# Two-layer mixer combining RWKV, convolution, windowed attention and latent attention

A Trainium2 kernel in Tile, and a series of changes to it. Each change is traced through the code, then its result is given.

Each of the two layers normalises its input, projects it with split high and low matmuls, runs four branches and merges them. The RWKV branch handles four pairs p in a loop; each pair's 768 positions form `NCH` = 12 chunks of 64, walked two at a time in both directions by `rwkv_chunk`. For each pair `rwkv_gram` builds masked products `G`, `rwkv_inverse` and `rwkv_factors` turn them into triangular factors in `self.TM`, and `chunk_front` and `chunk_back` apply the products and factors, carry the state `st["M"]` and collect readouts in `st["o"]`, which `rwkv_post` normalises and stores. Work for pair p + 1 is interleaved with the chunks of pair p. The framework orders accesses to a tile as the code writes them and hands out slots per tag, while independent ready work may move.

## The inputs

The reference program's inputs, by name, type and shape:

~~~text
x: float32 [1, 512, 1024]
c: float32 [1, 1024]
ctx: float32 [1, 256, 1024]
c_ctx: float32 [1024]
norm_w: float32 [2, 1024]
ada_w: float32 [2, 1024, 3072]
ada_b: float32 [2, 3072]
w_in: float32 [2, 1024, 10016]
rwkv_mu: float32 [2, 1664]
rwkv_w0: float32 [2, 2, 512]
rwkv_w_up: float32 [2, 2, 64, 512]
rwkv_a0: float32 [2, 2, 512]
rwkv_a_up: float32 [2, 2, 64, 512]
rwkv_k_k: float32 [2, 512]
rwkv_k_a: float32 [2, 512]
rwkv_r_k: float32 [2, 8, 64]
rwkv_gn_w: float32 [2, 512]
rwkv_gn_b: float32 [2, 512]
conv_w: float32 [2, 31, 512]
conv_b: float32 [2, 512]
conv_ln_w: float32 [2, 512]
conv_ln_b: float32 [2, 512]
attn_sink: float32 [2, 8]
mla_q_norm: float32 [2, 256]
mla_q_up: float32 [2, 256, 768]
mla_kv_norm: float32 [2, 128]
mla_kv_up: float32 [2, 128, 1024]
w_branch: float32 [2, 4, 512, 1024]
w_out: float32 [2, 1024, 1024]
final_norm_w: float32 [1024]
~~~

## The kernel

This version passes the check below. Parts that the changes do not touch are left out, as marked.

~~~python
import math
from contextlib import ExitStack
import numpy as np
import concourse.bass as bass
import concourse.tile as tile
from concourse import mybir
F32 = mybir.dt.float32
F32R = mybir.dt.float32r
BF16 = mybir.dt.bfloat16
AF = mybir.ActivationFunctionType
ALU = mybir.AluOpType
AX = mybir.AxisListType
PSUM = bass.MemoryType.PSUM
DRAM = bass.MemoryType.DRAM
D = 1024
KT = 8
TC, TX = 256, 512
TT_ = TC + TX
NL = 2
SEG_C, SEG_X = (0, TC), (TC, TT_)
C0 = math.exp(-0.5)
NCH = TT_ // 64
NCC = TC // 64
GT, GC, NG = 256, 4, 3
TILES = {}
def _tile_columns():
    cols = []
    def add(name, lst):
        TILES[name] = len(cols)
        cols.append(list(lst) + [-1] * (128 - len(lst)))
# ... lines 31 to 62 left out
def branch_rows(b, i):
    if b == 2:
        return list(range(64 * i, 64 * i + 64)) + list(range(64 * (4 + i), 64 * (4 + i) + 64))
    return list(range(128 * i, 128 * i + 128))
COLS = _tile_columns()
NT = len(COLS)
PAR = {}
def _par_layout():
    off = 0
    for name, n in (("nw", 8), ("adab", 24), ("mu", 13), ("w0", 8), ("a0", 8), ("kk", 4), ("ka", 4),
                    ("rk", 4), ("gnw", 4), ("gnb", 4), ("cb", 4), ("clw", 4), ("clb", 4), ("qn", 2),
                    ("kvn", 1), ("sink", 8), ("cw", 124), ("fnw", 8)):
        PAR[name] = (off, n)
        off += n
    return off
NPAR = _par_layout()
CST = {}
def _constants():
# ... lines 81 to 83 left out
    def add(name, a):
        nonlocal off
        CST[name] = (off, a.shape[1])
        parts.append(a.astype(f))
        off += a.shape[1]
# ... lines 89 to 92 left out
    add("mask", np.tile(np.concatenate([strict, incl], 1), (2, 1)))
    add("blk", np.kron(np.eye(2), np.ones((64, 64))))
    add("ones", np.ones((128, 128)))
    add("eye2", np.tile(np.eye(64), (2, 1)))
    add("scan", np.tile((np.arange(GT) % 64 != 0).astype(f)[None], (128, 1)))
    add("sel", (np.arange(128)[:, None] % 32 == np.arange(2)[None, :]).astype(f))
    return np.concatenate(parts, 1)
CONST = _constants()
NCONST = CONST.shape[1]
def _rope_tables():
# ... lines 103 to 125 left out
    return np.concatenate([np.tile(c, (2, 1)), np.tile(s, (2, 1)), m, rot, lo, hi], 1).astype(f)
ROPE = _rope_tables()
def pack(inp):
    f = np.float32
    A = {k: np.asarray(v) for k, v in inp.items()}
# ... lines 131 to 151 left out
    def put(name, a):
        o, n = PAR[name]
        par[:, :, o:o + n] = a.reshape(NL, n, 128).transpose(0, 2, 1)
# ... lines 155 to 169 left out
class Net:
    def __init__(self, es, tc, a, out, taps=None):
        self.es, self.tc, self.nc, self.a, self.out = es, tc, tc.nc, a, out
        self.taps = taps or {}
        self.uid = 0
        nc = self.nc
        self.cp = es.enter_context(tc.tile_pool(name="const", bufs=1))
        self.hp = es.enter_context(tc.tile_pool(name="hx", bufs=KT))
        self.wp = es.enter_context(tc.tile_pool(name="w", bufs=2))
        self.ps = es.enter_context(tc.tile_pool(name="ps", bufs=1, space=PSUM))
        self.dr = es.enter_context(tc.tile_pool(name="dr", bufs=1, space=DRAM))
        self.cst = self.cp.tile([128, NCONST], F32, name="cst")
        nc.sync.dma_start(self.cst, a["cst"])
    def n(self, s):
        self.uid += 1
        return f"{s}_{self.uid}"
    def c(self, name):
        o, n = CST[name]
        return self.cst[:, o:o + n]
    def pm(self, name, i=0, n=1):
        o, _ = PAR[name]
        return self.par[:, o + i:o + i + n]
    def pd(self, n=512):
        return self.ps.tile([128, n], F32, tag="d", name=self.n("d"), bufs=2)
    def pD(self, n):
        return self.psum("D", [128, 512], 4)[:, :n]
    def psum(self, tag, shape, bufs):
        return self.pp.tile(shape, F32, tag=tag, name=self.n(tag), bufs=bufs)
    def pA(self, shape):
        return self.psum("A", shape, 3)
    def pB(self, shape):
        return self.psum("B", shape, 1)
    def pE(self, shape):
        return self.psum("E", shape, 1)
    def pS(self):
        return self.psum("S", [128, 1024], 2)
    def pT(self, shape):
        return self.psum("T", shape, 1)
    def tap(self, name, ap):
        if name in self.taps:
            self.nc.sync.dma_start(self.taps[name], ap)
    def split_w(self, src, n=1024, pool=None, bufs=3):
# ... lines 212 to 214 left out
        for o in range(0, n, 512):
            raw = self.wp.tile([128, 512], F32, tag="raw", name=self.n("raw"), bufs=3)
            hi = pool.tile([128, 512], F32R, tag="wh", name=self.n("wh"), bufs=bufs)
            lo = pool.tile([128, 512], F32R, tag="wl", name=self.n("wl"), bufs=bufs)
# ... lines 219 to 224 left out
    def mm3(self, ps, wh, wl, xh, xl, first, last):
        mm = self.nc.tensor.matmul
        mm(ps, lhsT=wh, rhs=xh, start=first, stop=False)
        mm(ps, lhsT=wh, rhs=xl, start=False, stop=False)
        mm(ps, lhsT=wl, rhs=xh, start=False, stop=last)
# ... lines 230 to 240 left out
    def proj(self, l, name, segs):
        if (name, segs) in self.begun:
            return self.begun.pop((name, segs))
        return self.dense(self.split_w(self.a["w_in"][l, TILES[name]]), self.hx, segs)
# ... lines 245 to 253 left out
    def silu_c(self, xp):
        nc, cp = self.nc, self.cp
        cT = xp.tile([128, 16], F32, name="cT")
        nc.sync.dma_start(cT, self.a["cT"])
        th = xp.tile([128, 16], F32, name="cth")
        nc.scalar.activation(th, cT, AF.Tanh, scale=0.5)
        nc.vector.tensor_scalar(out=th, in0=th, scalar1=0.5, scalar2=0.5, op0=ALU.mult, op1=ALU.add)
        self.sc = cp.tile([128, KT, 32], F32, name="silc")
# ... lines 262 to 264 left out
    def ada(self, pool, bufs, psum, l, fts, mod, par):
        nc = self.nc
        m = min(2, len(fts))
        for g in range(0, len(fts), m):
            bank = psum([128, 130 * m])
            ps, pm = bank[:, :128 * m], bank[:, 128 * m:]
            for x, ft in enumerate(fts[g:g + m]):
                for h in range(2):
                    raw = pool.tile([128, 512], F32, tag="araw", name=self.n("ada"), bufs=bufs)
# ... lines 274 to 277 left out
            s = pool.tile([128, 128 * m], F32, tag="adas", name=self.n("adas"), bufs=min(bufs, 2))
            nc.scalar.copy(s, ps)
            o, _ = PAR["adab"]
            for x, ft in enumerate(fts[g:g + m]):
                pmx = pm[:, 2 * x:2 * x + 2]
                nc.tensor.matmul(pmx, lhsT=s[:, 128 * x:128 * x + 128], rhs=self.c("sel"), start=True, stop=True)
            for x, ft in enumerate(fts[g:g + m]):
                nc.scalar.activation(mod[:, ft, :], pm[:, 2 * x:2 * x + 2], AF.Identity, bias=par[:, o + ft:o + ft + 1])
    def ada_later(self, n=1):
        for _ in range(min(n, len(self.later))):
            self.ada(self.gp, 1, self.pT, *self.later.pop(0))
    def layer_params(self, l):
        nc, cp = self.nc, self.cp
        par = cp.tile([128, NPAR], F32, tag="par", name=f"par{l}", bufs=2)
        nc.sync.dma_start(par, self.a["par"][l])
        mod = cp.tile([128, 24, 2], F32, tag="mod", name=f"mod{l}", bufs=2)
        return par, mod
    def derived(self):
        nc = self.nc
        d = self.cp.tile([128, 64], F32, tag="dpar", name=self.n("dpar"), bufs=1)
# ... lines 298 to 306 left out
    def rstd(self, out, ps, scale, eps):
        nc = self.nc
        nc.vector.tensor_scalar(out=out, in0=ps, scalar1=scale, scalar2=eps, op0=ALU.mult, op1=ALU.add)
        nc.scalar.activation(out, out, AF.Sqrt)
        for i in range(0, out.shape[-1], 128):
            nc.vector.reciprocal(out[:, i:i + 128], out[:, i:i + 128])
    def norm_mod(self, pool, xt, sums):
        nc = self.nc
        A = self.cp.tile([128, KT, 2], F32, tag="modA", name=self.n("modA"), bufs=1)
        self.hx = [(self.hp.tile([128, TT_], F32R, tag="hxh", name=self.n("hxh")),
                    self.hp.tile([128, TT_], F32R, tag="hxl", name=self.n("hxl"))) for k in range(KT)]
        for j, (s0, s1) in enumerate((SEG_C, SEG_X)):
            n = s1 - s0
            rs = pool.tile([128, n], F32, tag=f"rs{j}", name=self.n("rs"), bufs=1)
            self.rstd(rs, sums[j], 1.0 / D, 1e-6)
            for k in range(KT):
# ... lines 323 to 328 left out
                t = pool.tile([128, n], F32, tag=f"hxt{j}", name=self.n("hxt"), bufs=3)
# ... lines 330 to 334 left out
    def shift_mix(self, rp, ps, m, o):
        nc = self.nc
        n = o.shape[-1]
        f = rp.tile([128, TX + 2], F32, tag="f", name=self.n("f"), bufs=FB)
        nc.gpsimd.memset(f[:, 0:n + 2:n + 1], 0.0)
        nc.scalar.copy(f[:, 1:1 + n], ps)
        nc.gpsimd.tensor_tensor(out=o, in0=f[:, 0:n], in1=f[:, 2:2 + n], op=ALU.add)
        nc.scalar.activation(f[:, 1:1 + n], f[:, 1:1 + n], AF.Identity, scale=self.dp["mu1"][:, m:m + 1])
        nc.vector.scalar_tensor_tensor(out=o, in0=o, scalar=self.dp["muh"][:, m:m + 1],
                                       in1=f[:, 1:1 + n], op0=ALU.mult, op1=ALU.add)
    def rwkv(self, l, rp):
# ... lines 346 to 348 left out
        for tag, n, bufs in (("KB", 1024, 4), ("KR", 1024, 4), ("v2", 512, 4), ("KBt", 512, 2), ("VU", 512, 2),
                             ("X0", 256, 2), ("Xc", 128, 2), ("M", 128, 3), ("MD", 128, 2), ("o0", 256, 1),
                             ("o1", 512, 1), ("gsq", 256, 1), ("G", 1024, 7)):
            rp.tile([128, n], F32, tag=tag, name=self.n(tag), bufs=bufs)
        self.TM = rp.tile([128, 2 * NCH, 64], F32, tag="TM", name=self.n("TM"), bufs=1)
        right = ExitStack()
        self.rq = rq = right.enter_context(self.tc.tile_pool(name=f"q{l}", bufs=1, side="right", reuse_waits="tile"))
        wa = rq.tile([128, TT_], F32, tag="wa", name=self.n("wa"), bufs=1)
        self.rkv = {}
        def lora(segs):
            for ps, (s0, s1) in zip(self.proj(l, "wa", segs), segs):
                self.shift_mix(rp, ps, 12, wa[:, s0:s1])
                nc.scalar.activation(wa[0:64, s0:s1], wa[0:64, s0:s1], AF.Tanh)
        units = self.side_units(l, rp)
        def fill(n):
            for _ in range(min(n, len(units))):
                units.pop(0)()
# ... lines 366 to 377 left out
        self.rwkv_factors(st, *self.rwkv_inverse(rp, st))
        self.rwkv_proj(l, rp, 1)
        fill(FILL[0])
        for p in range(4):
            nxt = None
            if p < 3:
                nxt = self.rwkv_state(l, rp, p + 1)
                self.rwkv_prep(rp, 0, wa, nxt)
            for c in (0, 2, 4, 6):
                self.rwkv_chunk(rp, st, c)
            if nxt:
                for g in range(1, NG):
                    self.rwkv_prep(rp, g, wa, nxt)
            self.rwkv_chunk(rp, st, 8)
            if nxt:
                self.rwkv_gram(rp, nxt)
                diag = self.rwkv_inverse(rp, nxt)
            self.rwkv_chunk(rp, st, 10)
            if nxt:
                self.rwkv_factors(nxt, *diag)
# ... lines 398 to 400 left out
            self.rwkv_post(rp, p, st)
# ... lines 402 to 405 left out
            fill(FILL[p + 1])
            st = nxt
        fill(len(units))
    def rwkv_proj(self, l, rp, p, names="kvr", segs=(SEG_C, SEG_X)):
        nc = self.nc
        for nm in names:
            sg = (SEG_X,) if self.last and nm == "r" else segs
            if (nm, p) not in self.rkv:
                self.rkv[nm, p] = self.dr.tile([128, TT_], F32, tag=f"{nm}mix", name=self.n(f"{nm}mix"), bufs=4)
            for ps, (s0, s1) in zip(self.proj(l, f"{nm}{p}", sg), sg):
                t = self.stage(rp, s1 - s0)
                self.shift_mix(rp, ps, 4 * "rkv".index(nm) + p, t)
                nc.sync.dma_start(self.rkv[nm, p][:, s0:s1], t)
    def stage(self, rp, n):
        return rp.tile([128, TX], F32, tag="stg", name=self.n("stg"), bufs=STG)[:, :n]
    def rwkv_state(self, l, rp, p):
        nc = self.nc
        st = {"p": p, "KB": {}, "KR": {}, "v2": {}, "M": None, "o": {}, "c": None}
        st["wup"] = self.rq.tile([128, 2, 128], F32, tag="wup", name=self.n("wup"), bufs=1)
        nc.sync.dma_start(st["wup"], self.a["w_up"][l].rearrange("p (d c) -> p d c", d=2)[:, :, 128 * p:128 * p + 128])
        st["Dl"] = rp.tile([128, 2, NCH], F32, tag="Dl", name=self.n("Dl"), bufs=2)
        st["bon"] = self.dr.tile([128, TT_], F32, tag="bon", name=self.n("bon"), bufs=2)
        return st
    def rwkv_prep(self, rp, g, wa, st):
# ... lines 430 to 434 left out
        for x in ((0,) if g == 0 else (1, 2) if g == 1 else ()):
            st["KB"][x] = rp.tile([128, 2, GC, 2, 64], F32, tag="KB", name=self.n("KB"), bufs=4)
            st["KR"][x] = rp.tile([128, GC, 2, 2, 64], F32, tag="KR", name=self.n("KR"), bufs=4)
            st["v2"][x] = rp.tile([128, GC, 2, 64], F32, tag="v2", name=self.n("v2"), bufs=4)
        dest = (g, (0, 2, 1)[g])
        ch = lambda ap: ap.rearrange("p (c t) -> p c t", t=64)
        T = lambda nm, tag="tmp", bufs=4: self.rq.tile([128, GT], F32, tag=tag, name=self.n(nm), bufs=bufs)
        V, S, P = nc.vector, nc.scalar, nc.gpsimd
        col = lambda nm, i: self.pm(nm, i)
        dcol = lambda nm, i: self.dp[nm][:, i:i + 1]
        Dl = st["Dl"]
        k, v, r = T("k", "k", 1), T("v", "v", 1), T("r", "r", 1)
        nc.sync.dma_start(k, self.rkv["k", p][:, s0:s1])
# ... lines 448 to 450 left out
        P.tensor_copy(st["v2"][dest[0]][:, :, 1, :], ch(v))
        S.copy(st["v2"][dest[1]][:, :, 0, :], ch(v)[:, ::-1, ::-1])
        sq = T("sq")
        S.activation(sq, k, AF.Square, scale=col("kk", p))
        ps = self.pE([128, n])
        nc.tensor.matmul(ps, lhsT=self.c("blk"), rhs=sq, start=True, stop=True)
        kk = T("kk", "kk", 1)
        V.tensor_scalar(out=kk, in0=ps, scalar1=1e-24, scalar2=None, op0=ALU.max)
# ... lines 459 to 461 left out
        for d in range(2):
            rv = (lambda ap: ap) if d == 0 else (lambda ap: ap[:, ::-1])
            KB, KR, c0 = st["KB"][dest[d]], st["KR"][dest[d]], GC * dest[d]
            dc = 4 * d + p
            ps = self.pE([128, n])
            nc.tensor.matmul(ps, lhsT=st["wup"][64:128, d], rhs=wa[64:128, s0:s1],
                             start=True, stop=True)
            th = T("th", "th", 1)
            S.activation(th, ps, AF.Tanh, bias=dcol("a0h", dc), scale=0.5)
            kd = T("kd", "kd", 2)
            S.activation(kd, th, AF.Identity, bias=dcol("ka1", p), scale=dcol("kah", p))
            P.tensor_tensor(out=kd, in0=kd, in1=k, op=ALU.mult)
            kds.append(kd)
            V.scalar_tensor_tensor(out=th, in0=th, scalar=1.0, in1=kk, op0=ALU.add, op1=ALU.mult)
            ps = self.pE([128, n])
            nc.tensor.matmul(ps, lhsT=st["wup"][0:64, d], rhs=wa[0:64, s0:s1],
                             start=True, stop=True)
            lw = T("lw")
            S.activation(rv(lw), ps, AF.Tanh, bias=dcol("w0h", dc), scale=0.5)
            V.tensor_scalar(out=lw, in0=lw, scalar1=-0.5 * C0, scalar2=-0.5 * C0, op0=ALU.mult, op1=ALU.add)
            L = T("L")
            V.tensor_tensor_scan(out=L, data0=self.c("scan"), data1=lw, initial=0.0, op0=ALU.mult, op1=ALU.add)
            E = self.rq.tile([128, GC, 65], F32, tag="E", name=self.n("E"), bufs=1)
# ... lines 485 to 487 left out
            en = lw
            V.tensor_copy(Dl[:, d, c0:c0 + GC], E[:, :, 64])
            xk, xb = (1, 0) if d == 0 else (0, 1)
            V.scalar_tensor_tensor(out=KR[:, :, 0, d, :], in0=ch(rv(k)), scalar=col("kk", p), in1=E[:, :, 0:64],
                                   op0=ALU.mult, op1=ALU.mult)
            if readout:
                V.tensor_tensor(out=KR[:, :, 1, d, :], in0=ch(rv(r)), in1=E[:, :, 1:65], op=ALU.mult)
            V.tensor_tensor(out=KB[:, d, :, xk, :], in0=ch(rv(kd)), in1=ch(en), op=ALU.mult)
            V.scalar_tensor_tensor(out=KB[:, d, :, xb, :], in0=ch(rv(th)), scalar=0.5, in1=ch(en),
                                   op0=ALU.mult, op1=ALU.mult)
        if readout:
            P.tensor_tensor(out=kds[0], in0=kds[0], in1=kds[1], op=ALU.add)
            V.scalar_tensor_tensor(out=kds[0], in0=r, scalar=col("rk", p), in1=kds[0], op0=ALU.mult, op1=ALU.mult)
            ps = self.pE([128, n])
            nc.tensor.matmul(ps, lhsT=self.c("blk"), rhs=kds[0], start=True, stop=True)
            bv = T("bv")
            V.tensor_tensor(out=bv, in0=v, in1=ps, op=ALU.mult)
            nc.sync.dma_start(st["bon"][:, s0:s1], bv)
    def rwkv_gram(self, rp, st):
        nc = self.nc
        mask = self.c("mask")
        st["G"] = []
        for c in range(0, NCH, 2):
            x, cl = c // GC, c % GC
            KB, KR = st["KB"][x], st["KR"][x]
            w = 64 if (self.last and x == 0) else 128
            G = rp.tile([128, 2, 2, 2, 128], F32, tag="G", name=self.n("G"), bufs=NCH // 2 + 1)
            st["G"].append(G)
            pss = [self.pA([128, 2, 2, 128]) for j in range(2)]
            for i in range(2):
                for d in range(2):
                    for j in range(2):
                        rows = slice(64 * j, 64 * j + 64)
                        nc.tensor.matmul(pss[j][:, i, d, :w],
                                         lhsT=KB[rows, d, cl + i].rearrange("p a b -> p (a b)"),
                                         rhs=KR[rows, cl + i, 0:w // 64, d, :],
                                         start=True, stop=True)
            for j, ps in enumerate(pss):
                nc.vector.tensor_tensor(out=G[:, j, :, :, :w].rearrange("p i d w -> p (i d) w"),
                                        in0=ps[:, :, :, :w].rearrange("p i d w -> p (i d) w"),
                                        in1=mask[:, :w].unsqueeze(1).to_broadcast([128, 4, w]), op=ALU.mult)
    def rwkv_inverse(self, rp, st):
        nc = self.nc
        V, S, P = nc.vector, nc.scalar, nc.gpsimd
        Gs = st["G"]
        nb = 2 * NCH
        T = lambda nm, tag: self.rq.tile([128, 32, 32], F32, tag=tag, name=self.n(nm), bufs=1)
        AT, B, X = T("AT", "AT"), T("B", "B"), T("X", "X")
        P.memset(AT[:, :, nb:32], 0.0)
        for x, G in enumerate(Gs):
            for d in range(2):
                for h in range(2):
                    b = slice(64 * d + 32 * h, 64 * d + 32 * h + 32)
                    S.copy(AT[b, :, 4 * x:4 * x + 4].rearrange("p t q -> p q t"),
                           G.rearrange("p j i d t -> p (j i) d t")[b, :, d, 32 * h:32 * h + 32])
        flat = lambda t: t.rearrange("p a b -> p (a b)")
        V.transpose(out=flat(B), in_=flat(AT))
        P.memset(X, 0.0)
        P.memset(flat(X)[:, ::33], 1.0)
        tmp = self.rq.tile([128, 256], F32, tag="Xt", name=self.n("Xt"), bufs=1)
        for t in range(31, 0, -1):
            w = 32 - t
            tv = tmp[:, :t * w].rearrange("p (s c) -> p s c", c=w)
            V.tensor_tensor(out=tv, in0=B[:, t, 0:t].unsqueeze(2).to_broadcast([128, t, w]),
                            in1=X[:, t:t + 1, t:32].to_broadcast([128, t, w]), op=ALU.mult)
            V.tensor_tensor(out=X[:, 0:t, t:32], in0=X[:, 0:t, t:32], in1=tv, op=ALU.subtract)
        U, TA = T("U", "AT"), T("TA", "B")
        V.transpose(out=TA.rearrange("p q s -> p s q"), in_=X)
        V.transpose(out=U.rearrange("p q t -> p t q"), in_=X.rearrange("p s t -> p t s"))
        return U, TA
    def rwkv_factors(self, st, U, TA):
        nc = self.nc
        S, P = nc.scalar, nc.gpsimd
        Gs, TM, nb = st["G"], self.TM, 2 * NCH
        Y = self.rq.tile([128, 32, 32], F32, tag="X", name=self.n("Y"), bufs=1)
        for d in range(2):
            b = slice(64 * d + 32, 64 * d + 64)
            if st["p"] == 0:
                P.tensor_scalar(out=TM[b, :, 0:32], in0=U[b, 0:nb, :], scalar1=0.0, scalar2=None, op0=ALU.mult)
            for h in range(2):
                b = slice(64 * d + 32 * h, 64 * d + 32 * h + 32)
                S.copy(TM[b, :, 32 * h:32 * h + 32], U[b, 0:nb, :])
        Gq = [G.rearrange("p j i d t -> p (j i) d t") for G in Gs]
        for q0, q1 in ((0, 16), (16, 24)):
            ps = self.pA([128, q1 - q0, 32])
            for q in range(q0, q1):
                for d in range(2):
                    a, b = slice(64 * d, 64 * d + 32), slice(64 * d + 32, 64 * d + 64)
                    nc.tensor.matmul(ps[b, q - q0, :], lhsT=Gq[q // 4][a, q % 4, d, 32:64], rhs=TA[a, q, :],
                                     start=True, stop=True)
            for d in range(2):
                b = slice(64 * d + 32, 64 * d + 64)
                S.copy(Y[b, q0:q1, :], ps[b])
            ps = self.pA([128, q1 - q0, 32])
            for q in range(q0, q1):
                for d in range(2):
                    a, b = slice(64 * d, 64 * d + 32), slice(64 * d + 32, 64 * d + 64)
                    nc.tensor.matmul(ps[a, q - q0, :], lhsT=Y[b, q, :], rhs=TM[b, q, 32:64], start=True, stop=True)
            for d in range(2):
                a = slice(64 * d, 64 * d + 32)
                S.mul(TM[a, q0:q1, 32:64], ps[a], -1.0)
    def rwkv_chunk(self, rp, st, c):
        cur = st["c"] or self.chunk_front(rp, st, c)
        st["c"] = self.chunk_front(rp, st, c + 2) if c + 2 < NCH else None
        self.chunk_back(rp, st, c, *cur)
    def chunk_front(self, rp, st, c):
        nc = self.nc
        V, S, mm = nc.vector, nc.scalar, nc.tensor.matmul
        half = (slice(0, 64), slice(64, 128))
        ident = self.c("ident")
        g, cl = c // GC, c % GC
        KB, v2, G = st["KB"][g], st["v2"][g], st["G"][c // 2]
        T = lambda nm, shape, bufs=2: rp.tile(shape, F32, tag=nm, name=self.n(nm), bufs=bufs)
        psa = self.pA([128, 2, 2, 128])
        psb = self.pA([128, 2, 2, 2, 64])
        for i in range(2):
            for d in range(2):
                nc.tensor.transpose(psa[:, i, d], KB[:, d, cl + i].rearrange("p a b -> p (a b)"), ident)
        for i in range(2):
            nc.tensor.transpose(psb[:, 0, i].rearrange("p a b -> p (a b)"),
                                v2[:, cl + i].rearrange("p a b -> p (a b)"), ident)
        KBt = T("KBt", [128, 2, 2, 2, 64])
        VU = T("VU", [128, 2, 2, 2, 64])
        X0 = T("X0", [128, 2, 2, 64])
        S.copy(KBt.rearrange("p i d j n -> p (i d j n)"), psa.rearrange("p i d n -> p (i d n)"))
        for d in range(2):
            h = half[1 - d]
            V.tensor_copy(VU[h, d], psb[h, 0])
        for i in range(2):
            for j in range(2):
                for d in range(2):
                    h = half[1 - d]
                    mm(psb[half[d], 1, i, j], lhsT=G[h, j, i, d, 0:64], rhs=VU[h, d, i, j], start=True, stop=True)
        S.mul(X0, psb[:, 1], -1.0)
        return KBt, VU, X0
    def chunk_back(self, rp, st, c, KBt, VU, X0):
        nc, tc = self.nc, self.tc
        V, S, P, mm = nc.vector, nc.scalar, nc.gpsimd, nc.tensor.matmul
        half = (slice(0, 64), slice(64, 128))
        g, cl = c // GC, c % GC
        KR, G, TM, Dl = st["KR"][g], st["G"][c // 2], self.TM, st["Dl"]
        T = lambda nm, shape, bufs=2: rp.tile(shape, F32, tag=nm, name=self.n(nm), bufs=bufs)
        read = not (self.last and g == 0)
        Ms = []
        for i in range(2):
            M = st["M"]
            Ms.append(M)
            D = Dl[:, :, c + i:c + i + 1]
            bank = self.pB([128, 2, 512])
            z = bank[:, :, 0:64]
            u, q = (bank[:, x, 64:192].rearrange("p (a b) -> p a b", a=2) for x in range(2))
            X = X0[:, i]
            if M is not None:
                for j in range(2):
                    for d in range(2):
                        mm(z[half[d], j], lhsT=KR[half[j], cl + i, 0, d, :], rhs=M[half[j], d], start=True, stop=True)
                X = T("Xc", [128, 2, 64])
                V.tensor_tensor(out=X, in0=X0[:, i], in1=z, op=ALU.subtract)
            for j in range(2):
                for d in range(2):
                    h = half[d]
                    mm(u[h, j], lhsT=TM[h, 2 * c + 2 * j + i, :], rhs=X[h, j], start=True, stop=True)
            S.copy(VU[half[0], 0, i], u[half[0]])
            V.tensor_copy(VU[half[1], 1, i], u[half[1]])
            if c + i == NCH - 1:
                break
            for d in range(2):
                for j in range(2):
                    mm(q[half[j], d], lhsT=KBt[:, i, d, j], rhs=VU[:, d, i, j], start=True, stop=True)
            st["M"] = M2 = T("M", [128, 2, 64], 3)
            if M is None:
                V.tensor_tensor(out=M2, in0=q, in1=D.to_broadcast([128, 2, 64]), op=ALU.mult)
                continue
            MD = T("MD", [128, 2, 64])
# ... lines 662 to 668 left out
        with tc.manual_schedule(engines={mybir.EngineType.PE}):
            for i in range(2):
                m0 = Ms[i]
                for d in range(2):
                    for j in range(2):
                        mm(po[half[j], d, i], lhsT=VU[:, d, i, j], rhs=G[:, j, i, d, 64:128],
                           start=True, stop=m0 is None)
                    if m0 is not None:
                        for j in range(2):
                            mm(po[half[j], d, i], lhsT=m0[half[j], d], rhs=KR[half[j], cl + i, 1, d, :],
                               start=False, stop=True)
        sg, e0, e1 = (0, 0, NCC) if g == 0 else (1, NCC, NCH)
        if c == e0:
            st["o"][sg] = rp.tile([128, 64 * (e1 - e0)], F32, tag=f"o{sg}", name=self.n("o"), bufs=1)
        o = st["o"][sg]
        for d in range(2):
# ... lines 685 to 687 left out
            if c < (e0 + e1) // 2:
                S.copy(dst, po[:, d])
            else:
                V.tensor_tensor(out=dst, in0=dst, in1=po[:, d], op=ALU.add)
    def rwkv_post(self, rp, p, st):
        nc = self.nc
        V, S = nc.vector, nc.scalar
        for g in range(1 if self.last else 0, NG):
            n = GT
            s0, s1 = GT * g, GT * g + GT
            b = 0 if g == 0 else s0 - TC
            x = st["o"][min(g, 1)][:, b:b + n]
            ps = self.pE([128, n])
            nc.tensor.matmul(ps, lhsT=self.c("blk"), rhs=x, start=True, stop=True)
            V.scalar_tensor_tensor(out=x, in0=ps, scalar=-1.0 / 64, in1=x, op0=ALU.mult, op1=ALU.add)
            sq = rp.tile([128, n], F32, tag="gsq", name=self.n("gsq"), bufs=1)
            S.activation(sq, x, AF.Square)
            ps = self.pE([128, n])
            nc.tensor.matmul(ps, lhsT=self.c("blk"), rhs=sq, start=True, stop=True)
            V.tensor_scalar(out=sq, in0=ps, scalar1=1.0 / 64, scalar2=64e-5, op0=ALU.mult, op1=ALU.add)
            S.activation(sq, sq, AF.Sqrt)
            V.reciprocal(sq, sq)
            V.tensor_tensor(out=x, in0=x, in1=sq, op=ALU.mult)
            S.activation(x, x, AF.Identity, bias=self.pm("gnb", p), scale=self.pm("gnw", p))
            bv = rp.tile([128, n], F32, tag="gsq", name=self.n("bl"), bufs=1)
            nc.sync.dma_start(bv, st["bon"][:, s0:s1])
            V.tensor_tensor(out=x, in0=x, in1=bv, op=ALU.add)
            nc.sync.dma_start(self.y[0][:, p, s0:s1], x)
    def side_units(self, l, rp):
        nc = self.nc
        V, S = nc.vector, nc.scalar
# ... lines 719 to 721 left out
        def store(name, t, s0, s1):
            if name not in self.sp:
                self.sp[name] = self.dr.tile([128, TT_], F32, tag="sp" + name, name=self.n("sp" + name), bufs=1)
            nc.sync.dma_start(self.sp[name][:, s0:s1], t)
        def plain(name, segs):
            for ps, (s0, s1) in zip(self.proj(l, name, segs), segs):
                t = self.stage(rp, s1 - s0)
                S.copy(t, ps)
                store(name, t, s0, s1)
# ... lines 731 to 739 left out
        def gate(b, i):
            for ps, (s0, s1) in zip(self.proj(l, f"z{b}{i}", full), full):
                t = self.stage(rp, s1 - s0)
                S.activation(t, ps, AF.Tanh, scale=0.5)
                V.scalar_tensor_tensor(out=t, in0=t, scalar=1.0, in1=ps, op0=ALU.add, op1=ALU.mult)
                store(f"z{b}{i}", t, s0, s1)
        def mix(b, f):
            for ps, (s0, s1) in zip(self.proj(l, f"g{b}{f}", full), full):
                t = self.stage(rp, s1 - s0)
                S.activation(t, ps, AF.Tanh, scale=0.5)
                store(f"g{b}{f}", t, s0, s1)
# ... lines 751 to 756 left out
    def conv_taps(self, l, rp, i):
        nc, tc = self.nc, self.tc
        V, S = nc.vector, nc.scalar
        with tc.high_priority(-1000000):
            self.cv[i] = self.dr.tile([128, TT_], F32, tag=f"cv{i}", name=self.n("cv"), bufs=1)
            for s0, s1 in (SEG_C, SEG_X) if l < NL - 1 else (SEG_X,):
                n = s1 - s0
                u = rp.tile([128, TX + 30], F32, tag="cu", name=self.n("cu"), bufs=1)
# ... lines 765 to 767 left out
                acc = rp.tile([128, TX], F32, tag="cacc", name=self.n("cacc"), bufs=1)[:, :n]
# ... lines 769 to 775 left out
    def conv_norm(self, l, cp):
        nc = self.nc
        V, S = nc.vector, nc.scalar
        segs = (SEG_X, SEG_C) if l < NL - 1 else (SEG_X,)
        ln = self.cp.tile([128, 8], F32, tag="lnh", name=self.n("lnh"), bufs=1)
# ... lines 781 to 783 left out
        for s0, s1 in segs:
            n = s1 - s0
            xs = []
            for i in range(4):
                x = cp.tile([128, TX], F32, tag="cx", name=self.n("cx"), bufs=4)[:, :n]
# ... lines 789 to 795 left out
            for i in range(4):
                V.scalar_tensor_tensor(out=xs[i], in0=ps, scalar=-1.0 / 512, in1=xs[i], op0=ALU.mult, op1=ALU.add)
                sq = cp.tile([128, TX], F32, tag="ctmp", name=self.n("csq"), bufs=1)[:, :n]
                S.activation(sq, xs[i], AF.Square)
                nc.tensor.matmul(pv, lhsT=self.c("ones"), rhs=sq, start=i == 0, stop=i == 3)
            r = cp.tile([128, TX], F32, tag="crs", name=self.n("crs"), bufs=1)[:, :n]
# ... lines 802 to 804 left out
            for i in range(4):
# ... lines 806 to 808 left out
                th = cp.tile([128, TX], F32, tag="ctmp", name=self.n("cth"), bufs=1)[:, :n]
# ... lines 810 to 812 left out
    def softmax(self, ap, rows, scale, sink=None):
        nc = self.nc
        V, S = nc.vector, nc.scalar
        n = len(rows)
        st = ap.tile([128, 6, 4], F32, tag="st", name=self.n("st"), bufs=3)
# ... lines 818 to 834 left out
    def pt_copy(self, out, in_):
        self.alt = getattr(self, "alt", 0) + 1
        if self.alt % 2:
            self.nc.scalar.copy(out, in_)
        else:
            self.nc.vector.tensor_copy(out, in_)
    def window_inputs(self, l):
        nc = self.nc
        self.wr = ExitStack()
        self.wq = ap = self.wr.enter_context(self.tc.tile_pool(name=f"wq{l}", bufs=1, side="right", reuse_waits="tile"))
        self.rt = ap.tile([128, 2 * TX + 384], F32, tag="rope", name=self.n("rope"), bufs=1)
        nc.sync.dma_start(self.rt[:, :2 * TX], self.a["rope"][:, :2 * TX])
        nc.sync.dma_start(self.rt[:, 2 * TX:], self.a["rope"][:, 3 * TX:])
        self.ak = ap.tile([128, TT_], F32, tag="ak", name=self.n("ak"), bufs=1)
        nc.sync.dma_start(self.ak, self.sp["ak"])
        self.aq = self.window_queries(TC, TT_)
        self.av = ap.tile([128, TT_], F32, tag="av", name=self.n("av"), bufs=1)
        nc.sync.dma_start(self.av, self.sp["av"])
    def window_queries(self, s0, s1):
        qs = []
        for i in range(4):
            q = self.wq.tile([128, TX], F32, tag="aq", name=self.n("aq"), bufs=4)[:, :s1 - s0]
            self.nc.sync.dma_start(q, self.sp[f"q{i}"][:, s0:s1])
            qs.append(q)
        return qs
    def window_rope(self):
        nc = self.nc
        rt = self.rt
        cos, sin, rot = rt[:, 0:TX], rt[:, TX:2 * TX], rt[:, 2 * TX:2 * TX + 128]
        self.mk = mk = self.wq.tile([128, 3, 128], BF16, tag="wmask", name=self.n("wmask"), bufs=1)
        nc.vector.tensor_copy(mk[:, 0:2], rt[:, 2 * TX + 128:].rearrange("p (a b) -> p a b", a=2))
        nc.vector.tensor_copy(mk[:, 2], self.c("ident"))
        for x in [self.ak[:, TC:]] + self.aq:
            ps = self.pE([128, TX])
            nc.tensor.matmul(ps, lhsT=rot, rhs=x, start=True, stop=True)
            t = self.wq.tile([128, TX], F32, tag="rtmp", name=self.n("rtmp"), bufs=1)
            nc.vector.tensor_tensor(out=t, in0=ps, in1=sin, op=ALU.mult)
            nc.vector.tensor_tensor(out=x, in0=x, in1=cos, op=ALU.mult)
            nc.gpsimd.tensor_tensor(out=x, in0=x, in1=t, op=ALU.add)
    def window(self, l, ap):
        nc = self.nc
        V, S, P_ = nc.vector, nc.scalar, nc.gpsimd
# ... lines 877 to 880 left out
        sk8 = self.cp.tile([128, 8], F32, tag="sk8", name=self.n("sk8"), bufs=1)
        V.tensor_scalar(out=sk8, in0=self.pm("sink", 0, 8), scalar1=8.0, scalar2=None, op0=ALU.mult)
        vt = ap.tile([128, 6, 128], F32, tag="avt", name=self.n("avt"), bufs=1)
# ... lines 884 to 889 left out
        units = 0
        def scores(q, rows, b, lo, hi, nb, lat):
            ps = self.pS()
            with self.tc.manual_schedule(engines={mybir.EngineType.PE}):
# ... lines 894 to 905 left out
        def readout(Ps, kblocks, kv, acc, dst):
            rows = slice(64 * kv, 64 * kv + 64)
            for x, kb in enumerate(kblocks):
# ... lines 909 to 911 left out
                PT = ap.tile([128, 512], F32, tag="aPT", name=self.n("aPT"), bufs=2)
# ... lines 913 to 915 left out
            if kv:
                st = ap.tile([128, 4, 128], F32, tag="aO", name=self.n("aO"), bufs=1)
                S.copy(st, acc)
                nc.sync.dma_start(dst, st)
        for seg in full[::-1]:
# ... lines 921 to 924 left out
            for b in range(nb):
# ... lines 926 to 928 left out
                for kv in range(2):
                    rows = slice(64 * kv, 64 * kv + 64)
                    Ps = [ap.tile([128, 640], F32, tag="aP", name=self.n("aP"), bufs=8)[:, :128 * len(kblocks)]
# ... lines 932 to 944 left out
    def hilo(self, pool, src, tag, rows=128, bufs=1):
        n = src.shape[-1]
        hi = pool.tile([128, n], F32R, tag=tag + "h", name=self.n(tag + "h"), bufs=bufs)
        lo = pool.tile([128, n], F32R, tag=tag + "l", name=self.n(tag + "l"), bufs=bufs)
        self.nc.scalar.copy(hi[:rows], src)
        self.nc.vector.tensor_tensor(out=lo[:rows], in0=src, in1=hi[:rows].bitcast(F32), op=ALU.subtract)
        return hi, lo
    def mla(self, l, ap):
        nc = self.nc
        V, S, P_ = nc.vector, nc.scalar, nc.gpsimd
# ... lines 955 to 957 left out
        rp = ap.tile([128, TX], F32, tag="rope", name=self.n("ropem"), bufs=1)
        nc.sync.dma_start(rp, self.a["rope"][:, 2 * TX:3 * TX])
        def load(name, s0, s1, tag):
            t = ap.tile([128, s1 - s0], F32, tag=tag, name=self.n(name), bufs=1)
            nc.sync.dma_start(t, self.sp[name][:, s0:s1])
            return t
        def weights(src, tag):
            w = ap.tile([128, src.shape[-1]], F32, tag="mPT", name=self.n("mw"), bufs=2)
            nc.sync.dma_start(w, src)
            return self.hilo(ap, w, tag)
        def normed(names, s0, s1, par):
            xs = [load(nm, s0, s1, tag) for nm, tag in zip(names, ("mqh", "mql"))]
            n = s1 - s0
            r = ap.tile([128, n], F32, tag="mO", name=self.n("mrs"), bufs=1)
            ps = self.pS()[:, :n]
            for i, x in enumerate(xs):
                sq = ap.tile([128, n], F32, tag="mtmp", name=self.n("msq"), bufs=1)
# ... lines 975 to 982 left out
        ckh = ap.tile([128, TT_], F32R, tag="ckh", name=self.n("ckh"), bufs=1)
        ckl = ap.tile([128, TT_], F32R, tag="ckl", name=self.n("ckl"), bufs=1)
# ... lines 985 to 988 left out
        vt = ap.tile([128, 6, 512], F32, tag="mvt", name=self.n("mvt"), bufs=1)
# ... lines 990 to 995 left out
        Kh = ap.tile([128, TT_], F32R, tag="mKh", name=self.n("mKh"), bufs=1)
        Kl = ap.tile([128, TT_], F32R, tag="mKl", name=self.n("mKl"), bufs=1)
        rr = slice(64, 96)
        kr = load("kr", TC, TT_, "mqh")
        t = ap.tile([128, TX], F32, tag="mtmp", name=self.n("mt"), bufs=1)
# ... lines 1001 to 1009 left out
        def readout(Ps, h, nb, nk, s0, s1):
# ... lines 1011 to 1013 left out
            for kb in range(nk):
# ... lines 1015 to 1017 left out
                PT = ap.tile([128, n], F32, tag="mPT", name=self.n("mPT"), bufs=2)
# ... lines 1019 to 1021 left out
            st = ap.tile([128, n], F32, tag="mO", name=self.n("mO"), bufs=1)
            S.copy(st[rows], acc[rows])
            nc.sync.dma_start(self.y[3][rows, h // 2, s0:s1], st[rows])
        for s0, s1 in full[::-1]:
# ... lines 1026 to 1031 left out
            for hp in range(4):
                qw = weights(self.a["q_up"][l][:, 512 * hp:512 * hp + 512], "mw")
                kuh, kul = weights(self.a["kv_up"][l][:, 128 * hp:128 * hp + 128], "mku")
                for hh in range(2):
# ... lines 1036 to 1048 left out
                    qf = ap.tile([128, n], F32, tag="mtmp", name=self.n("mqf"), bufs=1)
# ... lines 1050 to 1057 left out
                    def scores(b):
                        bs = slice(128 * b, 128 * b + 128)
                        ps = self.pS()
                        for k0 in range(0, t1, 512):
                            k1 = min(k0 + 512, t1)
                            self.mm3(ps[:, k0:k1], qh[0:96, bs], ql[0:96, bs], Kh[0:96, k0:k1], Kl[0:96, k0:k1], True, True)
                        return ps[:, :t1]
                    Ps = []
                    for b in range(nb):
                        P = ap.tile([128, TT_], F32, tag="mP", name=self.n("mP"), bufs=7)[:, :t1]
# ... lines 1068 to 1074 left out
    def merge(self, l, mp, gp, order):
        nc = self.nc
        V, S, P_ = nc.vector, nc.scalar, nc.gpsimd
# ... lines 1078 to 1080 left out
        for b in order:
            us = []
            for i in range(4):
                y = gp.tile([128, TT_], F32, tag="yl", name=self.n("yl"), bufs=1)
                nc.sync.dma_start(y[:, t0:t1], self.y[b][:, i, t0:t1])
                zt = gp.tile([128, TT_], F32, tag="zt", name=self.n("zt"), bufs=1)
                nc.sync.dma_start(zt[:, t0:t1], self.sp[f"z{b}{i}"][:, t0:t1])
                V.tensor_tensor(out=zt[:, t0:t1], in0=zt[:, t0:t1], in1=y[:, t0:t1], op=ALU.mult)
                uh = gp.tile([128, TT_], F32R, tag="uh", name=self.n("uh"), bufs=4)
                ul = gp.tile([128, TT_], F32R, tag="ul", name=self.n("ul"), bufs=4)
# ... lines 1091 to 1093 left out
            for f in range(8):
                th = gp.tile([128, TT_], F32, tag="gt", name=self.n("gt"), bufs=2)
# ... lines 1096 to 1102 left out
                if first:
                    m[f] = mp.tile([128, TT_], F32, tag="m", name=self.n("m"), bufs=8)
# ... lines 1105 to 1111 left out
        for f in range(8):
            hi = self.hp.tile([128, TT_], F32R, tag="hxh", name=self.n("mh"))
            lo = self.hp.tile([128, TT_], F32R, tag="hxl", name=self.n("ml"))
# ... lines 1115 to 1117 left out
        g = self.cp.tile([128, 8, 2], F32, tag="g4", name=self.n("g4"), bufs=1)
# ... lines 1119 to 1127 left out
        acc = gp.tile([128, TT_], F32, tag="zt", name=self.n("sqs"), bufs=1)
        sums = {h: self.pr.tile([128, h[1] - h[0]], F32, tag=f"R{i}", name=self.n("R"), bufs=1)
                for i, h in enumerate(halves)}
        for f, sg in steps:
            u0, u1 = sg[0][0], sg[-1][1]
            x = gp.tile([128, TT_], F32, tag="ul", name=self.n("xr"), bufs=4)
            nc.sync.dma_start(x[:, u0:u1], self.x_res[f][:, u0:u1])
            if xn[f] is None:
                xn[f] = mp.tile([128, TT_], F32, tag="m", name=self.n("xn"), bufs=8)
# ... lines 1137 to 1146 left out
            sq = acc if f == 0 else gp.tile([128, TT_], F32, tag="gt", name=self.n("sq"), bufs=2)
# ... lines 1148 to 1157 left out
    def final_norm(self, xn, ps, s0, s1):
        nc = self.nc
        n = s1 - s0
        y = self.fp.tile([128, KT, n], F32, tag="fy", name=self.n("fy"), bufs=2)
        for k in range(KT):
            nc.scalar.activation(y[:, k], xn[k][:, s0:s1], AF.Identity, scale=self.pm("fnw", k))
        rs = self.fp.tile([128, n], F32, tag="frs", name=self.n("frs"), bufs=2)
# ... lines 1165 to 1171 left out
    def run(self):
        nc, tc, a = self.nc, self.tc, self.a
        self.y = [self.dr.tile([128, 4, TT_], F32, name=f"y{b}") for b in range(4)]
        xt, held = [], ExitStack()
        xp = held.enter_context(tc.tile_pool(name="x0", bufs=1))
        self.silu_c(xp)
        for k in range(KT):
            t = xp.tile([128, TT_], F32, name=f"x{k}")
# ... lines 1180 to 1185 left out
        for l in range(NL):
            self.par, self.mod = nxt
            self.derived()
            if l == 0:
                self.pp = held.enter_context(tc.tile_pool(name="ps0", bufs=1, space=PSUM, reuse_waits="tile"))
# ... lines 1191 to 1193 left out
                acc = xp.tile([128, TT_], F32, name="sqs")
                nc.scalar.activation(acc, xt[0], AF.Square)
                for k in range(1, KT):
                    sq = xp.tile([128, TT_], F32, tag="sq", name=self.n("sq"), bufs=2)
# ... lines 1198 to 1204 left out
            pool = nmp.enter_context(tc.tile_pool(name=f"nm{l}", bufs=1, reuse_waits="tile"))
            if l > 0:
                self.pp = nmp.enter_context(tc.tile_pool(name=f"ps0{l}", bufs=1, space=PSUM, reuse_waits="tile"))
# ... lines 1208 to 1211 left out
            with tc.tile_pool(name=f"p1{l}", bufs=4, reuse_waits="tile") as rp, \
                    tc.tile_pool(name=f"ps1{l}", bufs=1, space=PSUM, reuse_waits="tile") as self.pp:
# ... lines 1214 to 1220 left out
            mp = held.enter_context(tc.tile_pool(name=f"m{l}", bufs=1, reuse_waits="tile"))
            with tc.tile_pool(name=f"g{l}", bufs=1, reuse_waits="tile") as gp:
                self.gp = gp
                with tc.tile_pool(name=f"ps2{l}", bufs=1, space=PSUM, reuse_waits="tile") as self.pp:
                    with tc.tile_pool(name=f"w{l}", bufs=1, reuse_waits="tile") as ap:
                        self.window(l, ap)
                    self.wr.close()
                    with tc.tile_pool(name=f"l{l}", bufs=1, reuse_waits="tile") as ap:
# ... lines 1229 to 1232 left out
                self.pr = held.enter_context(tc.tile_pool(name=f"psr{l}", bufs=1, space=PSUM, reuse_waits="tile"))
                with ExitStack() as fin:
                    if l == NL - 1:
                        self.fp = fin.enter_context(tc.tile_pool(name="fin", bufs=1, reuse_waits="tile"))
                    xt, sums = self.merge(l, mp, gp, (0, 1, 2, 3))
            if l < NL - 1:
                x1 = self.dr.tile([KT, 128, TT_], F32, name="x1")
# ... lines 1240 to 1243 left out
CONV_AT = 3
WARM = 8
PRIO = (0, 1000000)
FB, STG = 2, 2
FILL = (4, 4, 5, 7, 10)
AHEAD = tuple([(2, 7 - i) for i in range(n)] for n in (2, 8))
WA_SCALE = 64 ** -0.5
MLA_SCALE = 96 ** -0.5
def kernel(**inputs):
# ... lines 1253 to 1256 left out
    aps = {k: nc.dram_tensor(f"in_{k}", v.shape, mybir.dt.from_np(v.dtype), kind="ExternalInput").ap()
           for k, v in arrays.items()}
    out = nc.dram_tensor("out_y", (KT, 128, TX), F32, kind="ExternalOutput").ap()
# ... lines 1260 to 1265 left out
~~~

## The check

Each version is built for the chip and then run in the instruction-level simulator with its race detector on. The run must end, and the outputs must be finite and agree with the reference within bounds. A version can fail by a data race (a PSUM bank conflict among them), a semaphore race, a deadlock, NaN or inf, wrong values, a read of memory that it has not written, or a refusal by the build. The simulator fills memory that was never written with NaN and refuses most reads of bytes that still belong to an earlier tile. Tile gives a tile its slot at its first write; tiles of one tag take their slots in the order in which the code first writes them, while other ready work may be reordered; a deadlock over slots is found when the kernel is built.

## Change 1, to the kernel above

~~~diff
--- before.py
+++ after.py
@@ -375,7 +375,7 @@
         for g in range(NG):
             self.rwkv_prep(rp, g, wa, st)
         self.rwkv_gram(rp, st)
-        self.rwkv_factors(st, *self.rwkv_inverse(rp, st))
+        self.rwkv_inverse(rp, st)
         self.rwkv_proj(l, rp, 1)
         fill(FILL[0])
         for p in range(4):
~~~

Before the pair loop, the nested call of `rwkv_factors` on the result of `rwkv_inverse` becomes a call of `rwkv_inverse` alone, whose returned `U` and `TA` are dropped. Two things are to be checked: whether every part of `self.TM` that `chunk_back` reads for pair 0 has been written by then, and whether the slots of tags `AT` and `B` are released for the next `rwkv_inverse`.

`chunk_back` reads the factors in `mm(u[h, j], lhsT=TM[h, 2 * c + 2 * j + i, :], rhs=X[h, j], start=True, stop=True)`. `self.TM` is filled by `rwkv_factors`, and the first call left is `self.rwkv_factors(nxt, *diag)` in iteration p = 0, which stands after chunk 10. Pair 0 makes 12 × 4 = 48 reads before it, the first at c = 0, index 0. A tile gets its slot at its first write, so at that matmul the bytes are unwritten or still belong to an earlier tile. The read of `TM` is not allowed.

A second fault lies behind it: the block `TM[b, :, 0:32]` is zeroed only under `if st["p"] == 0:`, which no remaining call meets. Pair 0's first read comes earlier.

`U` is a tile of tag `AT` and `TA` one of tag `B`, each with one slot. With the result dropped, each has a single access, its `V.transpose`. The slot is released when that finishes, so the next `rwkv_inverse` can take both. This place holds.

Verdict: it reads memory that it has not written, or goes out of bounds.

Result: the version read memory that it had not written, or went out of bounds.

~~~text
RuntimeError: Attempt to read data for sbuf tensor TM_132_711 (id: 122) accessed memory that's potentially conflicting with
  - wl_112_535 (line 218, 
~~~

## Change 2, to the kernel above

~~~diff
--- before.py
+++ after.py
@@ -391,10 +391,7 @@
             self.rwkv_chunk(rp, st, 8)
             if nxt:
                 self.rwkv_gram(rp, nxt)
-                diag = self.rwkv_inverse(rp, nxt)
-            self.rwkv_chunk(rp, st, 10)
-            if nxt:
-                self.rwkv_factors(nxt, *diag)
+                self.rwkv_inverse(rp, nxt)
             if p == 2:
                 right.close()
                 self.window_inputs(l)
~~~

In the pair loop this removes the call `self.rwkv_chunk(rp, st, 10)` and the call of `rwkv_factors` for `nxt`, and keeps `rwkv_inverse` without using its result. Two things are to be checked: whether `self.TM` holds each pair's own factors when `chunk_back` reads it, and whether `st["o"]` has received the readouts of all chunks before `rwkv_post` reads it.

`self.rwkv_factors(st, *self.rwkv_inverse(rp, st))` before the loop still fills all 24 entries of `self.TM` for pair 0. Inside the loop `self.rwkv_inverse(rp, nxt)` computes `U` and `TA` for the next pair, but it ends at `return U, TA` and never touches `self.TM`. In iterations p = 1, 2 and 3 `chunk_back` reads `TM[h, 2 * c + 2 * j + i, :]` and multiplies by the factors of pair 0. The bytes are written and the reads are ordered, so nothing is refused; the products belong to the wrong pair.

For steps 4 to 11 the readout tile has e0 = 4, e1 = 12 and midpoint 8. Calls at c = 4 and 6 copy into `dst`; calls at c = 8 and 10 add to it. The call at 10 is gone, so `po` of steps 10 and 11 is missing for both d when `rwkv_post` reads `st["o"]`.

This fault is met first, since it already spoils pair 0, whose factors are right. Finite but wrong sums go through the normalisation into `self.y[0]`.

Verdict: it gives wrong values.

Result: the version gave wrong values.

~~~text
output 0 (1, 512, 1024): relative error 5.385e-01 (under 2e-2 is asked for); farthest at (0, 431, 445): 163.56753540039062 for -35.005741119384766
~~~

## Change 3, to the kernel above

~~~diff
--- before.py
+++ after.py
@@ -375,7 +375,7 @@
         for g in range(NG):
             self.rwkv_prep(rp, g, wa, st)
         self.rwkv_gram(rp, st)
-        self.rwkv_factors(st, *self.rwkv_inverse(rp, st))
+        self.rwkv_inverse(rp, st)
         self.rwkv_proj(l, rp, 1)
         fill(FILL[0])
         for p in range(4):
@@ -391,13 +391,11 @@
             self.rwkv_chunk(rp, st, 8)
             if nxt:
                 self.rwkv_gram(rp, nxt)
-                diag = self.rwkv_inverse(rp, nxt)
-            self.rwkv_chunk(rp, st, 10)
-            if nxt:
-                self.rwkv_factors(nxt, *diag)
+                self.rwkv_inverse(rp, nxt)
             if p == 2:
                 right.close()
                 self.window_inputs(l)
+            self.rwkv_chunk(rp, st, 10)
             self.rwkv_post(rp, p, st)
             if p == 3:
                 self.window_rope()
@@ -554,16 +552,12 @@
         U, TA = T("U", "AT"), T("TA", "B")
         V.transpose(out=TA.rearrange("p q s -> p s q"), in_=X)
         V.transpose(out=U.rearrange("p q t -> p t q"), in_=X.rearrange("p s t -> p t s"))
-        return U, TA
-    def rwkv_factors(self, st, U, TA):
-        nc = self.nc
-        S, P = nc.scalar, nc.gpsimd
-        Gs, TM, nb = st["G"], self.TM, 2 * NCH
-        Y = self.rq.tile([128, 32, 32], F32, tag="X", name=self.n("Y"), bufs=1)
+        Y = T("Y", "X")
+        TM = self.TM
         for d in range(2):
             b = slice(64 * d + 32, 64 * d + 64)
             if st["p"] == 0:
-                P.tensor_scalar(out=TM[b, :, 0:32], in0=U[b, 0:nb, :], scalar1=0.0, scalar2=None, op0=ALU.mult)
+                P.memset(TM[b, :, 0:32], 0.0)
             for h in range(2):
                 b = slice(64 * d + 32 * h, 64 * d + 32 * h + 32)
                 S.copy(TM[b, :, 32 * h:32 * h + 32], U[b, 0:nb, :])
~~~

This folds `rwkv_factors` into `rwkv_inverse`, moves `self.rwkv_chunk(rp, st, 10)` after the next pair's inverse and `right.close()`, and zeroes a block of `TM` with `P.memset`. Two things are to be checked: whether the block `TM[b, :, 0:32]` zeroed for pair 0 is zero for every pair, and whether `self.TM` still holds pair `p`'s factors when chunk 10 reads it.

For each d, four blocks of `TM` are written. The copies with h = 0 and h = 1 fill the two diagonal blocks, and `S.mul(TM[a, q0:q1, 32:64], ps[a], -1.0)` fills rows 64d to 64d + 31, columns 32 to 63. The fourth block, rows 64d + 32 to 64d + 63, columns 0 to 31, is written by `P.memset(TM[b, :, 0:32], 0.0)` for pair 0. `self.TM` is one tile for the whole branch and the later writes avoid that block, so it stays zero for every pair.

`rwkv_inverse` now contains the writes of `self.TM`. For p = 0, 1 and 2, `self.rwkv_inverse(rp, nxt)` stands before `self.rwkv_chunk(rp, st, 10)` in the code. Chunk 10 reads entries 2 * 10 + 2 * j + i, that is 20 to 23, of the same tile. Its reads are ordered after those writes and receive the factors of pair p + 1.

The wrong `u` enters `VU`, hence the state after step 10 and the readouts of steps 10 and 11. Only p = 3, with no `nxt`, reads its own factors in chunk 10. The values are wrong without any race.

Verdict: it gives wrong values.

Result: the version gave wrong values.

~~~text
output 0 (1, 512, 1024): relative error 3.426e-02 (under 2e-2 is asked for); farthest at (0, 434, 300): 30.305667877197266 for 12.736207962036133
~~~

## Change 4, to the kernel above

~~~diff
--- before.py
+++ after.py
@@ -558,16 +558,10 @@
     def rwkv_factors(self, st, U, TA):
         nc = self.nc
         S, P = nc.scalar, nc.gpsimd
-        Gs, TM, nb = st["G"], self.TM, 2 * NCH
+        TM, nb = self.TM, 2 * NCH
         Y = self.rq.tile([128, 32, 32], F32, tag="X", name=self.n("Y"), bufs=1)
-        for d in range(2):
-            b = slice(64 * d + 32, 64 * d + 64)
-            if st["p"] == 0:
-                P.tensor_scalar(out=TM[b, :, 0:32], in0=U[b, 0:nb, :], scalar1=0.0, scalar2=None, op0=ALU.mult)
-            for h in range(2):
-                b = slice(64 * d + 32 * h, 64 * d + 32 * h + 32)
-                S.copy(TM[b, :, 32 * h:32 * h + 32], U[b, 0:nb, :])
-        Gq = [G.rearrange("p j i d t -> p (j i) d t") for G in Gs]
+        Gq = [G.rearrange("p j i d t -> p (j i) d t") for G in st["G"]]
+        pss = []
         for q0, q1 in ((0, 16), (16, 24)):
             ps = self.pA([128, q1 - q0, 32])
             for q in range(q0, q1):
@@ -582,9 +576,17 @@
             for q in range(q0, q1):
                 for d in range(2):
                     a, b = slice(64 * d, 64 * d + 32), slice(64 * d + 32, 64 * d + 64)
-                    nc.tensor.matmul(ps[a, q - q0, :], lhsT=Y[b, q, :], rhs=TM[b, q, 32:64], start=True, stop=True)
-            for d in range(2):
-                a = slice(64 * d, 64 * d + 32)
+                    nc.tensor.matmul(ps[a, q - q0, :], lhsT=Y[b, q, :], rhs=U[b, q, :], start=True, stop=True)
+            pss.append((q0, q1, ps))
+        for d in range(2):
+            b = slice(64 * d + 32, 64 * d + 64)
+            if st["p"] == 0:
+                P.tensor_scalar(out=TM[b, :, 0:32], in0=U[b, 0:nb, :], scalar1=0.0, scalar2=None, op0=ALU.mult)
+            for h in range(2):
+                b = slice(64 * d + 32 * h, 64 * d + 32 * h + 32)
+                S.copy(TM[b, :, 32 * h:32 * h + 32], U[b, 0:nb, :])
+            a = slice(64 * d, 64 * d + 32)
+            for q0, q1, ps in pss:
                 S.mul(TM[a, q0:q1, 32:64], ps[a], -1.0)
     def rwkv_chunk(self, rp, st, c):
         cur = st["c"] or self.chunk_front(rp, st, c)
~~~

In `rwkv_factors` the second product now reads `U` instead of `TM`, and all writes of `TM` move after both passes, with the product tiles kept in `pss`. Two things are to be checked: whether the three slots of PSUM tag `A` suffice while `pss` holds its tiles, and whether `U[b, q, :]` equals what `TM[b, q, 32:64]` supplied and remains live until its last read.

Each of the two passes takes two tiles of tag `A`, which has three slots: t1 and t2, then t3 and t4. The largest is 16 × 32 = 512 fp32, one 2 KiB bank as the Trainium skill's page on PSUM gives it. `pss` holds t2 and t4. When t4 is first written, t2 and t3 occupy two slots, and t1 has been released by `S.copy(Y[b, q0:q1, :], ps[b])`, which precedes even t2's matmuls. Three slots suffice. The later `S.mul` waits for reads of `self.TM` by chunk 10, which stands earlier in the code and needs nothing from `pss`.

On rows 64d + 32 to 64d + 63 the replaced operand `TM[b, q, 32:64]` was filled by the h = 1 copy from `U[b, 0:nb, :]`, fp32 to fp32, with the same row and q. The product therefore sees equal numbers. `U` is the single slot of tag `AT`; the next tile of that tag is first written in a later `rwkv_inverse`, after every reader of `U` has released it. Three blocks of `TM` are still written for 24 entries before each pair's chunk 0, and the zero block, written for pair 0, is left alone by the later writes.

Verdict: it passes the check.

Result: the version passed the check.

## Change 5, to the kernel above

~~~diff
--- before.py
+++ after.py
@@ -348,9 +348,8 @@
         both = (SEG_C, SEG_X)
         for tag, n, bufs in (("KB", 1024, 4), ("KR", 1024, 4), ("v2", 512, 4), ("KBt", 512, 2), ("VU", 512, 2),
                              ("X0", 256, 2), ("Xc", 128, 2), ("M", 128, 3), ("MD", 128, 2), ("o0", 256, 1),
-                             ("o1", 512, 1), ("gsq", 256, 1), ("G", 1024, 7)):
+                             ("o1", 512, 1), ("gsq", 256, 1), ("G", 1024, 7), ("TM", 1536, 1)):
             rp.tile([128, n], F32, tag=tag, name=self.n(tag), bufs=bufs)
-        self.TM = rp.tile([128, 2 * NCH, 64], F32, tag="TM", name=self.n("TM"), bufs=1)
         right = ExitStack()
         self.rq = rq = right.enter_context(self.tc.tile_pool(name=f"q{l}", bufs=1, side="right", reuse_waits="tile"))
         wa = rq.tile([128, TT_], F32, tag="wa", name=self.n("wa"), bufs=1)
@@ -375,7 +374,7 @@
         for g in range(NG):
             self.rwkv_prep(rp, g, wa, st)
         self.rwkv_gram(rp, st)
-        self.rwkv_factors(st, *self.rwkv_inverse(rp, st))
+        self.rwkv_inverse(rp, st)
         self.rwkv_proj(l, rp, 1)
         fill(FILL[0])
         for p in range(4):
@@ -391,13 +390,11 @@
             self.rwkv_chunk(rp, st, 8)
             if nxt:
                 self.rwkv_gram(rp, nxt)
-                diag = self.rwkv_inverse(rp, nxt)
-            self.rwkv_chunk(rp, st, 10)
-            if nxt:
-                self.rwkv_factors(nxt, *diag)
+                self.rwkv_inverse(rp, nxt)
             if p == 2:
                 right.close()
                 self.window_inputs(l)
+            self.rwkv_chunk(rp, st, 10)
             self.rwkv_post(rp, p, st)
             if p == 3:
                 self.window_rope()
@@ -554,19 +551,15 @@
         U, TA = T("U", "AT"), T("TA", "B")
         V.transpose(out=TA.rearrange("p q s -> p s q"), in_=X)
         V.transpose(out=U.rearrange("p q t -> p t q"), in_=X.rearrange("p s t -> p t s"))
-        return U, TA
-    def rwkv_factors(self, st, U, TA):
-        nc = self.nc
-        S, P = nc.scalar, nc.gpsimd
-        Gs, TM, nb = st["G"], self.TM, 2 * NCH
-        Y = self.rq.tile([128, 32, 32], F32, tag="X", name=self.n("Y"), bufs=1)
+        Y = T("Y", "X")
+        TM = rp.tile([128, nb, 64], F32, tag="TM", name=self.n("TM"), bufs=1)
+        st["TM"] = TM
         for d in range(2):
             b = slice(64 * d + 32, 64 * d + 64)
-            if st["p"] == 0:
-                P.tensor_scalar(out=TM[b, :, 0:32], in0=U[b, 0:nb, :], scalar1=0.0, scalar2=None, op0=ALU.mult)
+            P.tensor_scalar(out=TM[b, :, 0:32], in0=U[b, 0:nb, :], scalar1=0.0, scalar2=None, op0=ALU.mult)
             for h in range(2):
                 b = slice(64 * d + 32 * h, 64 * d + 32 * h + 32)
-                S.copy(TM[b, :, 32 * h:32 * h + 32], U[b, 0:nb, :])
+                (S.copy if h else P.tensor_copy)(TM[b, :, 32 * h:32 * h + 32], U[b, 0:nb, :])
         Gq = [G.rearrange("p j i d t -> p (j i) d t") for G in Gs]
         for q0, q1 in ((0, 16), (16, 24)):
             ps = self.pA([128, q1 - q0, 32])
@@ -625,7 +618,7 @@
         V, S, P, mm = nc.vector, nc.scalar, nc.gpsimd, nc.tensor.matmul
         half = (slice(0, 64), slice(64, 128))
         g, cl = c // GC, c % GC
-        KR, G, TM, Dl = st["KR"][g], st["G"][c // 2], self.TM, st["Dl"]
+        KR, G, TM, Dl = st["KR"][g], st["G"][c // 2], st["TM"], st["Dl"]
         T = lambda nm, shape, bufs=2: rp.tile(shape, F32, tag=nm, name=self.n(nm), bufs=bufs)
         read = not (self.last and g == 0)
         Ms = []
~~~

This folds `rwkv_factors` into `rwkv_inverse`, makes `TM` a per-pair tile of a one-slot tag kept in `st["TM"]`, and moves chunk 10 after the next pair's inverse. Two things are to be checked: whether chunk 10's reads of the old `TM` can finish without anything that waits for the new one, and whether each new `TM` is fully written before `chunk_back` reads it.

Tag `TM` has one slot, so the first write of the new `TM` waits until pair p's `u` matmuls in chunk 10 have read entries 20 to 23. The front of chunk 10 was built inside the call with c = 8. Up to that last `u`, `chunk_back` takes PSUM tag `B` through `pB` and the `rp` tags `Xc`, `M` and `MD`; `rwkv_inverse` and `window_inputs` use none of these. The `ps` tile whose matmul reads the new `TM` may wait in tag `A`, but `u` needs no `A` slot. `G` has seven slots: six for `nxt` and one for chunk 10. No circle closes.

Each new `TM` gets its zero block without the p = 0 condition, two diagonal copies, and the product block for q = 0 to 15 and 16 to 23. That is every row and column of 24 entries. `chunk_back` reads `st["TM"]`, whose pair was set in `rwkv_inverse`, and its reads depend on those writes.

Verdict: it passes the check.

Result: the version passed the check.

## Change 6, on top of change 5

~~~diff
--- before.py
+++ after.py
@@ -394,7 +394,6 @@
             if p == 2:
                 right.close()
                 self.window_inputs(l)
-            self.rwkv_chunk(rp, st, 10)
             self.rwkv_post(rp, p, st)
             if p == 3:
                 self.window_rope()
~~~

This removes the call `self.rwkv_chunk(rp, st, 10)`, the only one for that chunk, from the pair loop. Two things are to be checked: whether the `KBt`, `VU` and `X0` tiles that `chunk_front` stored in `st["c"]` release their slots for the next pair, and whether `st["o"]` contains the readouts of all chunks when `rwkv_post` reads it.

The call with c = 8 runs `chunk_front(rp, st, c + 2)`, which writes `KBt`, `VU` and `X0` for chunk 10 and stores them in `st["c"]`. Each tag has two slots. `KBt` is written by one `S.copy`, `X0` by `S.mul(X0, psb[:, 1], -1.0)`, and half of `VU` is written and read by the matmuls into `psb`. With no `chunk_back` for them, those are all their accesses, so the slots come free when the front ends. The next pair's fronts obtain them, and the one `TM` slot is free after chunk 8. Nothing blocks.

For the second segment e0 = 4, e1 = 12 and the midpoint is 8. Chunks 4 and 6 copy `po[:, d]` into `dst`; chunks 8 and 10 add to it. Each call brings 2 × 64 columns for each of two directions, so without chunk 10 there are 256 columns of additions in place of 512.

`rwkv_post` reads `st["o"]` with the readouts of steps 10 and 11 missing in every pair, and stores finite, wrong values to `self.y[0]`.

Verdict: it gives wrong values.

Result: the version gave wrong values.

~~~text
output 0 (1, 512, 1024): relative error 5.351e-01 (under 2e-2 is asked for); farthest at (0, 98, 318): 107.3165512084961 for -94.0774917602539
~~~

## Change 7, on top of change 5

~~~diff
--- before.py
+++ after.py
@@ -348,8 +348,9 @@
         both = (SEG_C, SEG_X)
         for tag, n, bufs in (("KB", 1024, 4), ("KR", 1024, 4), ("v2", 512, 4), ("KBt", 512, 2), ("VU", 512, 2),
                              ("X0", 256, 2), ("Xc", 128, 2), ("M", 128, 3), ("MD", 128, 2), ("o0", 256, 1),
-                             ("o1", 512, 1), ("gsq", 256, 1), ("G", 1024, 7), ("TM", 1536, 1)):
+                             ("o1", 512, 1), ("gsq", 256, 1), ("G", 1024, 7)):
             rp.tile([128, n], F32, tag=tag, name=self.n(tag), bufs=bufs)
+        self.TM = rp.tile([128, 2 * NCH, 64], F32, tag="TM", name=self.n("TM"), bufs=1)
         right = ExitStack()
         self.rq = rq = right.enter_context(self.tc.tile_pool(name=f"q{l}", bufs=1, side="right", reuse_waits="tile"))
         wa = rq.tile([128, TT_], F32, tag="wa", name=self.n("wa"), bufs=1)
@@ -394,7 +395,6 @@
             if p == 2:
                 right.close()
                 self.window_inputs(l)
-            self.rwkv_chunk(rp, st, 10)
             self.rwkv_post(rp, p, st)
             if p == 3:
                 self.window_rope()
@@ -552,14 +552,14 @@
         V.transpose(out=TA.rearrange("p q s -> p s q"), in_=X)
         V.transpose(out=U.rearrange("p q t -> p t q"), in_=X.rearrange("p s t -> p t s"))
         Y = T("Y", "X")
-        TM = rp.tile([128, nb, 64], F32, tag="TM", name=self.n("TM"), bufs=1)
-        st["TM"] = TM
+        TM = self.TM
         for d in range(2):
             b = slice(64 * d + 32, 64 * d + 64)
-            P.tensor_scalar(out=TM[b, :, 0:32], in0=U[b, 0:nb, :], scalar1=0.0, scalar2=None, op0=ALU.mult)
+            if st["p"] == 0:
+                P.memset(TM[b, :, 0:32], 0.0)
             for h in range(2):
                 b = slice(64 * d + 32 * h, 64 * d + 32 * h + 32)
-                (S.copy if h else P.tensor_copy)(TM[b, :, 32 * h:32 * h + 32], U[b, 0:nb, :])
+                S.copy(TM[b, :, 32 * h:32 * h + 32], U[b, 0:nb, :])
         Gq = [G.rearrange("p j i d t -> p (j i) d t") for G in Gs]
         for q0, q1 in ((0, 16), (16, 24)):
             ps = self.pA([128, q1 - q0, 32])
@@ -618,7 +618,7 @@
         V, S, P, mm = nc.vector, nc.scalar, nc.gpsimd, nc.tensor.matmul
         half = (slice(0, 64), slice(64, 128))
         g, cl = c // GC, c % GC
-        KR, G, TM, Dl = st["KR"][g], st["G"][c // 2], st["TM"], st["Dl"]
+        KR, G, TM, Dl = st["KR"][g], st["G"][c // 2], self.TM, st["Dl"]
         T = lambda nm, shape, bufs=2: rp.tile(shape, F32, tag=nm, name=self.n(nm), bufs=bufs)
         read = not (self.last and g == 0)
         Ms = []
~~~

This returns `TM` to one tile `self.TM` shared by all pairs, zeroes its block by `P.memset` for pair 0 only, and removes the call `self.rwkv_chunk(rp, st, 10)`. Two things are to be checked: whether `st["o"]` holds every chunk's readout before `rwkv_post`, and whether every read of `self.TM` for pair `p` precedes the writes that `rwkv_inverse` makes for `nxt`.

In `chunk_back` the readouts of steps 4 to 11 share one tile with e0 = 4, e1 = 12 and midpoint 8. The calls at c = 4 and 6 take `S.copy(dst, po[:, d])`, and those at 8 and 10 take the `ALU.add` branch. The loop now calls c = 0, 2, 4, 6 and 8 only. The front of chunk 10 is built during the call at 8 and left in `st["c"]`; its `chunk_back` never runs. Steps 10 and 11 contribute nothing in either direction when `rwkv_post` reads `st["o"]`.

The last read of `self.TM` for pair p is then in chunk 8, at entries up to 2 * 8 + 2 + 1 = 19. `self.rwkv_inverse(rp, nxt)` follows it in the code, and the framework keeps its writes to the same tile behind those reads. The block zeroed by `P.memset(TM[b, :, 0:32], 0.0)` for pair 0 lies outside the other writes and stays zero. This place holds.

The missing additions alone decide: all four pairs normalise and store incomplete sums.

Verdict: it gives wrong values.

Result: the version gave wrong values.

~~~text
output 0 (1, 512, 1024): relative error 5.351e-01 (under 2e-2 is asked for); farthest at (0, 98, 318): 107.3165512084961 for -94.07701873779297
~~~
